# A change to a kernel

A Trainium2 kernel in Tile. Each change is traced through the code before it is run; then its result is given, and at the end why.

## The inputs

From the reference program:

~~~python
D_MODEL = 1024
BATCH = 1
SEQ = 256
DEPTH = 1
HEAD_DIM = 64
N_HEADS_MOBA = 8
N_HEADS_SB = 8
MOBA_WIDTH = N_HEADS_MOBA * HEAD_DIM
SB_WIDTH = N_HEADS_SB * HEAD_DIM
N_BRANCHES = 2
IN_WIDTH = 3 * MOBA_WIDTH + 3 * SB_WIDTH + N_BRANCHES * D_MODEL
MOBA_BLOCK = 256
MOBA_TOPK = 3
MOBA_Q_CHUNK = 16
SB_Q_BLOCK = 128
D_FF = 2816
CONV_WIDTH = 3
REL_BUCKETS = 32
REL_MAX_DIST = 128
NORM_EPS = 1e-6
NEG_INF = -1e30
DEPTH_2 = 2
CHUNK = 64
ROPE_THETA = 10000.0
EPS = 1e-6
Q_BLOCK = 128
DSA_Q_BLOCK = 32
A_HEADS = D_MODEL // (4 * HEAD_DIM)
A_VDIM = 2 * HEAD_DIM
B_HEADS = D_MODEL // (2 * HEAD_DIM)
IDX_HEADS = 8
IDX_DIM = 32
TOPK_MAX = 256
C_HEADS = D_MODEL // HEAD_DIM
C_LEFT_CHUNKS = 8
MAX_REL = 256
REL_TABLE = MAX_REL + CHUNK
MIX_WIDTH = A_HEADS * A_VDIM + B_HEADS * HEAD_DIM
EVEN_PROJ = sum(EVEN_SIZES)
EVEN_SPLITS = [sum(EVEN_SIZES[:i + 1]) for i in range(len(EVEN_SIZES) - 1)]
_drawn_inputs = setup_inputs
def setup_inputs(seed=0):
    out = dict(first_inputs(seed))
    for name, value in second_inputs(seed + 1).items():
        if name != "x":
            out[name + "_2"] = value
    return out
def setup_inputs(seed=0):
    import zlib
    import numpy as np
    out = dict(_drawn_inputs(seed))
    spreads = {}
    factors = {'even_subln_2': 52.358, 'odd_rel_bias_2': 6.353, 'b_conv': 2.82, 'norm_g_2': 3.088}
    for name, (base, spread) in spreads.items():
        noise = np.random.default_rng([zlib.crc32(name.encode()), seed]).standard_normal(out[name].shape)
        drawn = base * np.exp(spread * noise) if base else spread * noise
        out[name] = __import__('jax').numpy.asarray(drawn.astype(out[name].dtype))
    for name, factor in factors.items():
        out[name] = (out[name] * factor).astype(out[name].dtype)
    return out
~~~

## The kernel

This version passes the check below. Parts that the changes do not touch are left out, as marked.

~~~python
import math
from contextlib import ExitStack
import numpy as np
import concourse.bass as bass
import concourse.tile as tile
from concourse import mybir
F32 = mybir.dt.float32
F32R = mybir.dt.float32r
AF = mybir.ActivationFunctionType
ALU = mybir.AluOpType
AX = mybir.AxisListType
S = 256
# ... lines 13 to 31 left out
def u_cols(name, srcs, k=8):
    subs = []
    w = sum(x[2] for x in srcs)
    for i in range(0, k, 2):
        dmas, off = [], 0
        for src, c0, cw in srcs:
            s = src[i * 128:(i + 2) * 128, c0:c0 + cw].rearrange("(a p) n -> p a n", p=128)
            dmas.append((off, cw, w, s))
            off += cw
        subs.append(Sub(dmas, 2 * w, [(i + a, 0, a * w, w) for a in range(2)]))
    return Unit(name, subs)
# ... lines 43 to 48 left out
class Builder:
    def __init__(self, ctx, tc, a, out):
# ... lines 51 to 53 left out
        pp = ctx.enter_context(tc.tile_pool(name="ps", bufs=1, space=bass.MemoryType.PSUM))
# ... lines 55 to 60 left out
        self.F = T([128, NF * 1024], F32, "F")
# ... lines 62 to 68 left out
        self.mod = T([128, 48], F32, "mod")
# ... lines 70 to 72 left out
        self.PS = pp.tile([128, 8, 512], F32, name="PS")
# ... lines 74 to 82 left out
    def f(self, i, n=1):
        return self.F[:, i * 1024:(i + n) * 1024]
    def h(self, i):
        return self.F[:, i * 512:(i + 1) * 512]
    def bank(self, b):
        return self.PS[:, b, :]
# ... lines 89 to 97 left out
    def trbank(self):
        self.trb ^= 1
        return 6 + self.trb
    def split(self, H, L, src, engine="act"):
        nc = self.nc
        if engine == "act":
            nc.scalar.activation(H, src, AF.Copy)
# ... lines 105 to 112 left out
    def issue(self):
        if self.dmapos >= len(self.stream):
            return
        kind, e = self.stream[self.dmapos]
        r = self.raw[self.dmapos % NRAW]
        self.dmapos += 1
        if kind == "ada":
            self.nc.sync.dma_start(r, self.a["w_adaT"][e * 128:(e + 1) * 128, :])
            return
        for off, cw, w, src in e.dmas:
            k = e.n // w
            dst = r[:, :e.n].rearrange("p (a n) -> p a n", a=k)[:, :, off:off + cw]
            self.nc.sync.dma_start(dst, src)
    def prep_one(self):
        kind, e = self.stream[self.pos]
        r = self.raw[self.pos % NRAW]
        self.pos += 1
        if kind == "ada":
            self.nc.vector.tensor_tensor_reduce(r, r, self.cb, 1.0, self.vec[:, V_BADA + e:V_BADA + e + 1],
                                                ALU.mult, ALU.add, self.mod[:, e:e + 1])
# ... lines 133 to 137 left out
    def pump(self, limit=None):
        while self.pos < len(self.stream):
            if self.stream[self.pos][0] == "sub" and self.hl - self.released >= NB:
                break
            if limit is not None:
# ... lines 143 to 146 left out
    def use(self, t, sub, lhs, out, first, last):
# ... lines 148 to 153 left out
        for kt in kts:
            xH, xL = lhs(kt)
            ps = [q for q in sub.parts if q[0] == kt]
            for _, n, off, w in ps:
# ... lines 158 to 162 left out
            for _, n, off, w in ps:
# ... lines 164 to 183 left out
    def tick(self):
# ... lines 185 to 187 left out
        while self.side and self.credit >= 1:
            self.credit -= 1
            self.side.pop(0)()
# ... lines 191 to 194 left out
    def drain(self):
        self.flush_due()
        while self.side:
            self.side.pop(0)()
            self.flush_due()
    def zip_steps(self, units, run):
        n = len(units)
        for i in range(n + 2):
            if i >= 2:
                run(1, units[i - 2])
            if i < n:
                run(0, units[i])
    def rstd(self, ss, out, eps, scale=None):
        nc = self.nc
        tot = self.s1()
        nc.vector.scalar_tensor_tensor(tot, ss[:, 0:1], eps, ss[:, 1:2], op0=ALU.add, op1=ALU.add)
        nc.gpsimd.tensor_tensor(out, tot, self.mhalf[:, 0:1], op=ALU.pow)
    def sumsq_x(self, t):
        nc = self.nc
        ss = self.s1(2)
        for i in range(2):
            nc.scalar.activation(self.junk, self.x[:, t, i * 512:(i + 1) * 512], AF.Square,
                                 scale=1.0 / 32, accum_out=ss[:, i:i + 1])
# ... lines 218 to 220 left out
    def pre_T(self, t, src, g):
        nc = self.nc
        banks = []
        for b in range(2):
            ps = self.bank(self.trbank())
# ... lines 226 to 229 left out
            for c in range(4):
                kt = b * 4 + c
                nc.scalar.activation(self.XT[:, 0, t, kt, :], ps[:, c * 128:(c + 1) * 128], AF.Identity,
                                     scale=g[:, kt:kt + 1])
            for c in range(4):
                kt = b * 4 + c
                nc.vector.scalar_tensor_tensor(self.XT[:, 1, t, kt, :], ps[:, c * 128:(c + 1) * 128],
                                               g[:, kt:kt + 1], self.XT[:, 0, t, kt, :].bitcast(F32),
                                               op0=ALU.mult, op1=ALU.subtract)
# ... lines 239 to 242 left out
    def postnorm2(self, t, banks, half, gslot, yslot):
# ... lines 244 to 247 left out
        def sq(n):
            nc.scalar.activation(self.junk, self.bank(banks[n]), AF.Square, scale=sc, accum_out=ss[:, n:n + 1])
        def mul(n):
            c = slice(n * 512, (n + 1) * 512)
            nc.vector.tensor_tensor(yg[:, c], self.bank(banks[n]), self.f(gslot)[:, c], op=ALU.mult)
# ... lines 253 to 257 left out
        for n in range(2):
            c = slice(n * 512, (n + 1) * 512)
            nc.vector.scalar_tensor_tensor(self.x[:, t, c], yg[:, c], r, self.x[:, t, c], op0=ALU.mult, op1=ALU.add)
    def boundary2(self, t, banks, half, gpre, delay, yslot):
        self.postnorm2(t, banks, half, 0, yslot)
        if gpre is None:
# ... lines 264 to 267 left out
        self.next_pre(t, gpre, delay)
    def next_pre(self, t, gpre, delay):
# ... lines 270 to 272 left out
        self.later(delay, lambda: self.pre_T(t, self.x[:, t, :], g))
        self.prenorm2(t, g)
    def gain(self, src_row):
        self.nc.gpsimd.dma_start(self.f(0), src_row.to_broadcast([128, 1024]))
    def tr_hidden(self, hid, nchunk, slot):
        nc = self.nc
        ps = self.bank(self.trbank())
# ... lines 280 to 290 left out
    def ffn_units(self, name, wg, c0, wu, c1, wd):
        us = []
        for j in range(5):
            us.append(("G", j, u_cols(f"{name}G{j}", [(wg, c0 + j * 512, 512)])))
            us.append(("U", j, u_cols(f"{name}U{j}", [(wu, c1 + j * 512, 512)])))
            if j:
                us.append(("D", j - 1, u_rows(f"{name}D{j - 1}", wd, (j - 1) * 512, 4, (j - 1) * 4)))
        us.append(("T", 5, u_cols(f"{name}T", [(wg, c0 + 2560, 256), (wu, c1 + 2560, 256)])))
        us.append(("D", 4, u_rows(f"{name}D4", wd, 2048, 4, 16)))
        us.append(("D", 5, u_rows(f"{name}D5", wd, 2560, 2, 20)))
        return us
    def ffn2(self, us, grow, half, gpre):
# ... lines 303 to 305 left out
        def run(t, e):
# ... lines 307 to 319 left out
            if kind == "G":
                nc.scalar.activation(sg, ps, AF.Silu, scale=r)
            elif kind == "U":
                nc.vector.scalar_tensor_tensor(hid, ps, r, sg, op0=ALU.mult, op1=ALU.mult)
                self.later(2, lambda: self.tr_hidden(hid, 4, slot))
            else:
                nc.scalar.activation(sg[:, :256], ps[:, :256], AF.Silu, scale=r)
                nc.vector.scalar_tensor_tensor(hid[:, :256], ps[:, 256:], r, sg[:, :256], op0=ALU.mult,
                                               op1=ALU.mult)
                self.later(2, lambda: self.tr_hidden(hid, 2, slot))
        self.zip_steps(us, run)
    def conv(self, t, src, ch, n, ub, out, after=None):
        nc = self.nc
        ps = self.bank(self.trbank())
# ... lines 334 to 340 left out
        nc.scalar.activation(u[:, :, 2:], ps[:, :n * 128].rearrange("p (c s) -> p c s", c=n), AF.Copy)
# ... lines 342 to 344 left out
        for c in range(n):
            o = out[:, c * 128:(c + 1) * 128]
            nc.scalar.activation(o, u[:, c, 2:130], AF.Identity, scale=wc(2, c),
                                 bias=self.vec[:, V_BC + ch + c:V_BC + ch + c + 1])
        for k in (1, 0):
            for c in range(n):
                o = out[:, c * 128:(c + 1) * 128]
                nc.vector.scalar_tensor_tensor(o, u[:, c, k:k + 128], wc(k, c), o, op0=ALU.mult, op1=ALU.add)
    def ffn1(self, us):
        nc = self.nc
        nc.gpsimd.dma_start(self.f(0), self.a["g_final"].to_broadcast([128, 1024]))
        def finish(t, j, n, cv, cg):
            nc.scalar.activation(cg, cg, AF.Gelu_apprx_tanh)
            nc.vector.tensor_tensor(cg, cg, cv, op=ALU.mult)
# ... lines 359 to 361 left out
        def run(t, e):
# ... lines 363 to 372 left out
            ev = self.h(4 + (1 if kind == "U" else 0))
            cv, cg = self.h(6 + t), self.h(8 + t)
            nc.scalar.activation(ev, ps, AF.Copy)
            if kind == "G":
                self.later(1, lambda: self.conv(t, ev, j * 4, 4, self.f(6), cv))
            elif kind == "U":
                def go():
                    self.conv(t, ev, 22 + j * 4, 4, self.f(7), cg)
                    finish(t, j, 4, cv, cg)
                self.later(1, go)
            else:
                def go2():
                    self.conv(t, ev[:, :256], 20, 2, self.f(6), cv[:, :256])
                    self.conv(t, ev[:, 256:], 42, 2, self.f(7), cg[:, :256])
                    finish(t, j, 2, cv[:, :256], cg[:, :256])
                self.later(1, go2)
        self.zip_steps(us, run)
    def boundary_final(self, t, bk):
        nc = self.nc
        tmp = self.f(2 + t)
        for n in range(2):
            nc.vector.tensor_tensor(tmp[:, n * 512:(n + 1) * 512], self.bank(bk[n]),
                                    self.f(1)[:, n * 512:(n + 1) * 512], op=ALU.mult)
        nc.vector.tensor_tensor(self.x[:, t, :], self.x[:, t, :], tmp, op=ALU.add)
# ... lines 397 to 399 left out
        nc.vector.scalar_tensor_tensor(self.x[:, t, :], self.x[:, t, :], r, self.f(0), op0=ALU.mult,
                                       op1=ALU.mult)
        self.next_pre(t, 0, 4)
    def tr_split(self, src, ncol, H, L):
        nc = self.nc
        ps = self.bank(self.trbank())
# ... lines 406 to 411 left out
    def k_views(self, slots):
        return [self.R[s].rearrange("p (c s) -> p c s", c=4) for s in slots]
    def attn_pu(self, t, q, k, v, hs, ocol, bias, mode, lamn=None, dst=None, fslot=1):
# ... lines 415 to 419 left out
        def ps_of(i):
            return self.PS[:, 2 + i % 2, (i // 2) * W:(i // 2 + 1) * W]
# ... lines 422 to 428 left out
        def soft():
            mx = self.s1(4)
            sm = st[0] = self.s1(4)
            for i in (0, 2, 1, 3):
                nc.vector.tensor_tensor_reduce(sf[:, i, :], ps_of(i), bias(i), 1.0, -3.0e38, ALU.add, ALU.max,
                                               mx[:, i:i + 1])
            nc.vector.tensor_scalar(mx, mx, -1.0, None, op0=ALU.mult)
            for i in (0, 2, 1, 3):
                nc.scalar.activation(sf[:, i, :], sf[:, i, :], AF.Exp, bias=mx[:, i:i + 1],
                                     accum_out=sm[:, i:i + 1])
        def comb():
            r = self.s1(4)
            nc.vector.reciprocal(r, st[0])
            for i in (0, 1):
                rl = self.s1()
                nc.vector.tensor_scalar(rl, r[:, 2 * i + 1:2 * i + 2], lamn, None, op0=ALU.mult)
                nc.vector.tensor_scalar(sf[:, 2 * i + 1, :], sf[:, 2 * i + 1, :], rl, None, op0=ALU.mult)
                nc.vector.scalar_tensor_tensor(sf[:, 2 * i, :], sf[:, 2 * i, :], r[:, 2 * i:2 * i + 1],
                                               sf[:, 2 * i + 1, :], op0=ALU.mult, op1=ALU.add)
        def scale():
            r = self.s1(4)
            nc.vector.reciprocal(r, st[0])
            for i in range(4):
                nc.vector.tensor_scalar(sf[:, i, :], sf[:, i, :], r[:, i:i + 1], None, op0=ALU.mult)
# ... lines 453 to 455 left out
        def tr():
            for kt in range(t + 1):
                ps = self.bank(self.trbank())
                for m, i in enumerate(rows):
                    nc.tensor.transpose(ps[:, m * 128:(m + 1) * 128], sf[:, i, kt * 128:(kt + 1) * 128], self.ident)
                R = self.R[10 + (kt if t else self.trb)]
                pt[kt] = R
                self.split(R[:, :nh * 128], R[:, 512:512 + nh * 128], ps[:, :nh * 128])
        def pv_diff():
            o = self.bank(4 + t)
            for m in range(nh):
                oc = ocol + m * 128
                for kt in range(t + 1):
                    R = pt[kt]
                    x = (R[:, m * 128:(m + 1) * 128], R[:, 512 + m * 128:512 + (m + 1) * 128])
                    self.mm3(o[:, oc:oc + 128], x, [y[:, oc:oc + 128] for y in v(kt)], kt == 0, kt == t)
        def pv():
            self.ob ^= 1
            o = self.bank(4 + self.ob)
            for m in range(2):
                oc = ocol + m * 128
                for kt in range(t + 1):
                    R = pt[kt]
                    x = [R[:, i * 512 + m * 256:i * 512 + (m + 1) * 256] for i in range(2)]
                    w = [y[:, oc:oc + 128] for y in v(kt)]
                    self.mm3(o[:, m * 256:(m + 1) * 256], w, x, kt == 0, kt == t)
            o4 = o.rearrange("p (m h s) -> p m h s", m=2, h=2)
            d = dst.rearrange("p (c s) -> p c s", s=128)[:, hs // 2:hs // 2 + 2, :]
            nc.scalar.activation(d[0:64], o4[0:64, :, 0, :], AF.Copy)
            nc.vector.tensor_copy(d[64:128], o4[64:128, :, 1, :])
        if mode == "diff":
            return [qk, lambda: (soft(), comb()), tr, pv_diff]
        return [qk, lambda: (soft(), scale()), tr, pv]
    def pipeline(self, pus):
        out = []
        n = len(pus)
        for i in range(n + 2):
            if i < n:
                out.append(pus[i][0])
            if 0 <= i - 1 < n:
                out.append(pus[i - 1][2])
            if i < n:
                out.append(pus[i][1])
            if 0 <= i - 1 < n:
                out.append(pus[i - 1][3])
        return out
    def o_split(self, t, o, kt0):
        self.split(self.XT[:, 0, t, kt0:kt0 + 4, :], self.XT[:, 1, t, kt0:kt0 + 4, :],
                   o.rearrange("p (c s) -> p c s", c=4))
    def o_T(self, t, o, kt0):
        self.tr_split(o, 4, self.XT[:, 0, t, kt0:kt0 + 4, :], self.XT[:, 1, t, kt0:kt0 + 4, :])
    def split_v(self, ps, r, slot, w=512):
        nc = self.nc
        R = self.R[slot]
        H, L = R[:, :w], R[:, 512:512 + w]
        if r is None:
            self.split(H, L, ps)
        else:
            nc.scalar.activation(H, ps, AF.Identity, scale=r)
            nc.vector.scalar_tensor_tensor(L, ps, r, H.bitcast(F32), op0=ALU.mult, op1=ALU.subtract)
    def v_of(self, slots):
        return lambda kt: (self.R[slots[kt]][:, :512], self.R[slots[kt]][:, 512:])
    def block1(self):
# ... lines 519 to 547 stand in the diff
            for t in range(2):
                bias = lambda i, t=t, g=g: self.f(6 + g).rearrange("p (i w) -> p i w", i=4)[
                    :, i, (0 if t else 128):256]
                pus.append(self.attn_pu(t, qa[t], ka, self.v_of(va), g * 4, g * 256, bias, "soft", dst=oa[t],
                                        fslot=1 + len(pus) % 2))
        tasks = self.pipeline(pus)
# ... lines 554 to 569 stand in the diff
                    self.drain()
                self.split_v(self.bank(b), None, vb[t])
                if t == 1:
                    self.later(1, lambda: self.side.extend(self.sb_tasks(qb, kb, vb)))
            else:
# ... lines 575 to 581 stand in the diff
            for s in (3, 6):
                nc.scalar.activation(self.f(s + t), self.f(s + t), AF.Sigmoid)
        ybk = {0: ((0, 1), (2, 3)), 1: ((4, 5), (0, 1))}
        def runy(t, e):
            kind, u = e
            bk = ybk[t][kind == "ys"]
            slot = (10 if kind == "ya" else 2) + t
            self.mm(t, u, self.lhsR(slot), lambda n: self.bank(bk[n]), 0, 3)
            g = self.f((3 if kind == "ya" else 6) + t)
            for n in range(2):
                gn = g[:, n * 512:(n + 1) * 512]
                nc.vector.tensor_tensor(gn, self.bank(bk[n]), gn, op=ALU.mult)
            if kind == "ys":
                nc.vector.tensor_tensor(g, g, self.f(3 + t), op=ALU.add)
                self.later(3, lambda: (
                    self.tr_split(g[:, :512], 4, self.XT[:, 0, t, 0:4, :], self.XT[:, 1, t, 0:4, :]),
                    self.tr_split(g[:, 512:], 4, self.XT[:, 0, t, 4:8, :], self.XT[:, 1, t, 4:8, :])))
        self.zip_steps([("ya", us["ya"]), ("ys", us["ys"])], runy)
        self.col_to_row(16, self.f(1))
        def runo(t, e):
            kind, u = e
            bk = (2, 3) if t == 0 else (4, 5)
            self.mm(t, u, lhs[t], lambda n: self.bank(bk[n]), 0, 7)
            if kind == "o1":
                self.boundary_mix1(t, bk)
        self.zip_steps([("o0", us["o0"]), ("o1", us["o1"])], runo)
        self.later(6, lambda: self.col_to_row(40, self.f(1)))
        self.ffn1(self.b1f)
    def keep(self, n):
        r = self.kept[:, self.kp:self.kp + n]
        self.kp += n
        return r
    def col_to_row(self, c0, dst):
        nc = self.nc
        for b in range(2):
            ps = self.bank(self.trbank())
            for c in range(4):
                nc.tensor.transpose(ps[:, c * 128:(c + 1) * 128],
                                    self.mod[:, c0 + b * 4 + c:c0 + b * 4 + c + 1].to_broadcast([128, 128]),
                                    self.ident)
            nc.scalar.activation(dst[:, b * 512:(b + 1) * 512], ps, AF.Copy)
    def boundary_mix1(self, t, bk):
        nc = self.nc
        tmp = self.f(3 + t)
        for n in range(2):
            nc.vector.tensor_tensor(tmp[:, n * 512:(n + 1) * 512], self.bank(bk[n]),
                                    self.f(1)[:, n * 512:(n + 1) * 512], op=ALU.mult)
        nc.vector.tensor_tensor(self.x[:, t, :], self.x[:, t, :], tmp, op=ALU.add)
        ss = self.sumsq_x(t)
        r = self.s1()
        self.rstd(ss, r, EPS)
        nc.scalar.activation(tmp, self.x[:, t, :], AF.Identity, scale=r)
        if t == 0:
            nc.vector.scalar_tensor_tensor(self.sc[:, 8:16], self.mod[:, 32:40], 1.0,
                                           self.vec[:, V_GFFN:V_GFFN + 8], op0=ALU.add, op1=ALU.mult)
        def go():
            for b in range(2):
                ps = self.bank(self.trbank())
                for c in range(4):
                    kt = b * 4 + c
                    nc.tensor.transpose(ps[:, c * 128:(c + 1) * 128], tmp[:, kt * 128:(kt + 1) * 128], self.ident)
                m = self.h(12 + t * 2 + b)
                for c in range(4):
                    kt = b * 4 + c
                    nc.vector.tensor_scalar(m[:, c * 128:(c + 1) * 128], ps[:, c * 128:(c + 1) * 128],
                                            self.sc[:, 8 + kt:9 + kt], self.mod[:, 24 + kt:25 + kt], op0=ALU.mult,
                                            op1=ALU.add)
# ... lines 649 to 658 stand in the diff
        if rope is not None:
            rope(ev)
        if kind == "q":
            H, L = self.q_views(slots[t])
        else:
            H, L = [y[:, :, t * 128:(t + 1) * 128] for y in self.k_views(slots)]
        self.later(delay, lambda: self.tr_split(ev, 4, H, L))
    def sb_tasks(self, q, k, v):
        nc = self.nc
        kv = self.k_views(k)
        qv = self.k_views(q)
        z = self.PS[:, 2:4, 0:384]
        A = self.f(1)[:, :768].rearrange("p (h w) -> p h w", h=2)
        sp = self.f(2)[:, :768].rearrange("p (h w) -> p h w", h=2)
        R3 = lambda i: self.R[i][:, :768].rearrange("p (h w) -> p h w", h=2)
        sH, sL, aH, aL = R3(2), R3(3), R3(4), R3(5)
        vv = self.v_of(v)
        def diag(x):
            for c in (0, 256):
                nc.gpsimd.affine_select(out=x[:, :, c:c + 128], in_=x[:, :, c:c + 128], pattern=[[0, 2], [1, 128]],
                                        compare_op=ALU.is_gt, fill=0.0, base=0, channel_multiplier=-1)
        def pu(p):
            def qk():
                for j in range(2):
                    p0 = j * 64
                    o = self.bank(2 + j)
                    for kt, c, w in ((0, 0, 256), (1, 256, 128)):
                        kk = [y[p0:p0 + 64, p, kt * 128:(kt + 1) * 128] for y in kv]
                        self.mm3(o[:, c:c + w], kk, [y[p0:p0 + 64, p, kt * 128:256] for y in qv], kt == 0, False)
            def s1():
                nc.scalar.activation(A, z, AF.Abs)
                nc.scalar.activation(A, A, AF.Exp, scale=-1.0)
                nc.scalar.activation(A, A, AF.Ln, bias=1.0)
                nc.vector.scalar_tensor_tensor(sp, z, 0.0, A, op0=ALU.max, op1=ALU.add)
                diag(sp)
                self.split(sH, sL, sp)
            def acc():
                for j in range(2):
                    o = self.bank(2 + j)
                    for y in (sH, sL):
                        nc.tensor.matmul(o[:, 0:384], lhsT=self.tri, rhs=y[:, j, :], start=False, stop=False,
                                         skip_group_check=True)
                    for y in (sH, sL):
                        nc.tensor.matmul(o[:, 128:256], lhsT=self.ones, rhs=y[:, j, 256:384], start=False,
                                         stop=y is sL, skip_group_check=True)
            def s2():
                nc.scalar.activation(A, z, AF.Exp)
                diag(A)
                self.split(aH, aL, A)
            def pv():
                self.ob ^= 1
                o = self.bank(4 + self.ob)
                o3 = o.rearrange("p (h s) -> p h s", h=2)
                c = p * 128
                w0, w1 = [[y[:, c:c + 128] for y in vv(kt)] for kt in range(2)]
                x0 = [y[:, :, 0:256] for y in (aH, aL)]
                x1 = [y[:, :, 256:384] for y in (aH, aL)]
                self.mm3(o3, w0, x0, True, False)
                self.mm3(o3[:, :, 128:256], w1, x1, False, True)
                d = self.f(5).rearrange("p (t c s) -> p t c s", t=2, c=4)[:, :, p, :]
                o4 = o.rearrange("p (h t s) -> p h t s", h=2, t=2)
                nc.scalar.activation(d[0:64], o4[0:64, 0], AF.Copy)
# ... lines 721 to 738 left out
    def odd(self, us, grow, gpre):
# ... lines 740 to 753 left out
        def pus(half, t):
            out = []
            for g in range(2):
                bias = lambda i, g=g: self.f(6 + g).rearrange("p (i w) -> p i w", i=4)[:, i, (0 if t else 128):256]
                out.append(self.attn_pu(t, q[half][t], k[half], self.v_of(v[half]), g * 4, g * 256, bias, "soft",
                                        dst=o[half][t], fslot=1 + g))
            return out
        def run(t, e):
# ... lines 762 to 764 left out
            if kind == "q":
                if t not in r8:
                    r8[t] = self.keep(1)
                    nc.vector.tensor_scalar(r8[t], rs[t], 0.125, None, op0=ALU.mult)
                self.evac_qk(t, b, "q", q[half], 6 + t, r8[t])
            elif kind == "k":
                self.evac_qk(t, b, "k", k[half], 8 + t, rs[t])
            else:
                if half and t == 0:
                    self.drain()
                self.split_v(self.bank(b), rs[t], v[half][t])
# ... lines 776 to 785 left out
        for half in range(2):
            for kind in "qkv":
                seq.append((kind, half, us[kind + str(half)]))
        self.mixer_tail(seq, run, us, gpre, (4, 1))
    def mixer_tail(self, seq, run, us, gpre, yslots):
        self.zip_steps(seq, run)
        def wo(t):
            bk = (0, 1) if t == 0 else (2, 3)
            for n in ("o0", "o1"):
                self.mm(t, us[n], self.lhsX(t), lambda n: self.bank(bk[n]), 0, 7)
            self.boundary2(t, bk, False, gpre, 6 if t == 0 else 4, yslots[t])
        self.flush_due()
        while len(self.side) > self.left:
            self.side.pop(0)()
# ... lines 800 to 802 left out
    def even(self, us, grow, gpre):
# ... lines 804 to 815 left out
        def rope(t, ev, nh, dim, scr):
            hd = dim // 2
            c0, s0 = (C_COS, C_SIN) if dim == 64 else (C_COS3, C_SIN3)
            co = self.cst[:, c0 + t * dim:c0 + (t + 1) * dim][:, None, :].to_broadcast([128, nh, dim])
            si = self.cst[:, s0 + t * dim:s0 + (t + 1) * dim].rearrange("p (two d) -> p two d", two=2)
            si = si[:, None, :, :].to_broadcast([128, nh, 2, hd])
            e3 = ev.rearrange("p (h d) -> p h d", h=nh)
            e4 = ev.rearrange("p (h two d) -> p h two d", h=nh, two=2)
            s = scr[:, :nh * dim]
            nc.vector.tensor_tensor(s.rearrange("p (h two d) -> p h two d", h=nh, two=2), e4[:, :, ::-1, :], si,
                                    op=ALU.mult)
            nc.vector.tensor_tensor(e3, e3, co, op=ALU.mult)
            nc.vector.tensor_tensor(ev, ev, s, op=ALU.add)
        def idx_evac(t, b):
            xi = self.h(6 + t)[:, :512]
            nc.scalar.activation(xi[:, :296], self.bank(b)[:, :296], AF.Identity, scale=rs[t])
            nc.vector.tensor_scalar(wi[:, t * 8:t * 8 + 8], xi[:, 288:296], 1.0 / 16, None, op0=ALU.mult)
            rope(t, xi[:, :288], 9, 32, self.h(8 + t))
            nc.vector.tensor_copy(xi[:, 288:384].rearrange("p (c d) -> p c d", c=3),
                                  xi[:, 256:288][:, None, :].to_broadcast([128, 3, 32]))
# ... lines 836 to 838 left out
        def score_tasks(t):
# ... lines 840 to 853 left out
            def wsum():
                s = acc[t]
                cmv = self.cm[:, 256 - W:256]
                for hh in range(8):
                    g, c = hh % 4, hh // 4
                    nc.vector.scalar_tensor_tensor(s, rel[:, g, c], wi[:, t * 8 + hh:t * 8 + hh + 1],
                                                   cmv if hh == 0 else s, op0=ALU.mult, op1=ALU.add)
            def top(n):
                for _ in range(n):
# ... lines 863 to 865 left out
            def mask():
                nc.vector.tensor_scalar(acc[t], acc[t], -2.0e38, NEG, op0=ALU.is_gt, op1=ALU.mult)
            return [qk, relu, wsum] + [lambda: top(2)] * 4 + [mask]
        def soft_pus(t):
            out = []
            for g in range(2):
                out.append(self.attn_pu(t, bq[t], bk_, self.v_of(bv), g * 4, g * 256, lambda i: acc[t], "soft",
                                        dst=ob[t], fslot=1 + g))
# ... lines 874 to 881 left out
        def diff_norm(t):
# ... lines 883 to 887 left out
            nc.vector.tensor_scalar(ss, ss, 1.0 / 128, EPS, op0=ALU.mult, op1=ALU.add)
            nc.gpsimd.tensor_tensor(r, ss, self.mhalf, op=ALU.pow)
            for m in range(4):
                nc.vector.scalar_tensor_tensor(oa[t][:, m * 128:(m + 1) * 128], ps[:, m * 128:(m + 1) * 128],
                                               r[:, m:m + 1], self.subln, op0=ALU.mult, op1=ALU.mult)
        def run(t, e):
# ... lines 894 to 897 left out
            rp = lambda ev: rope(t, ev, 8, 64, scr)
            if kind == "i":
                r8[t] = self.keep(1)
                nc.vector.tensor_scalar(r8[t], rs[t], 0.125, None, op0=ALU.mult)
# ... lines 902 to 904 left out
            elif kind in ("bq", "aq"):
                self.evac_qk(t, b, "q", bq if kind == "bq" else aq, 6 + t, r8[t], rp, 3)
            elif kind in ("bk", "ak"):
                self.evac_qk(t, b, "k", bk_ if kind == "bk" else ak, 8 + t, rs[t], rp, 3)
            elif kind == "bv":
                self.split_v(self.bank(b), rs[t], bv[t])
# ... lines 911 to 913 left out
            else:
                if t == 0:
                    self.drain()
                self.split_v(self.bank(b), rs[t], av[t])
                ts = self.pipeline(diff_pus(t)) + [lambda: diff_norm(t)]
                ts += [lambda: self.o_split(t, ob[t], 4), lambda: self.o_T(t, oa[t], 0)]
                self.side.extend(ts)
                self.left = len(ts)
        seq = [(n, us[n]) for n in ("i", "bq", "bk", "bv", "aq", "ak", "av")]
        self.mixer_tail(seq, run, us, gpre, (3, 4))
    def tables(self):
        nc, a = self.nc, self.a
        oh = self.F[0:32, 5 * 1024:5 * 1024 + 384]
        rel = self.F[0:32, 5 * 1024 + 384:5 * 1024 + 392]
        exch = self.F[:, 5 * 1024 + 776:5 * 1024 + 904]
        nc.gpsimd.dma_start(exch, a["exch"])
        nc.gpsimd.dma_start(oh, a["onehot"])
        nc.gpsimd.dma_start(rel, a["rel_biasT"])
        ps = self.PS[0:8, 6, 0:384]
        nc.tensor.matmul(ps, lhsT=rel, rhs=oh, start=True, stop=True)
        rrow = self.F[0:8, 5 * 1024 + 392:5 * 1024 + 776]
        nc.vector.tensor_copy(rrow, ps)
        nc.vector.memset(rrow[:, 256:384], NEG)
        scr = self.dram.tile([8, 384], F32, name="relrows")
        nc.gpsimd.dma_start(scr, rrow)
        for g in range(2):
            fg = self.f(6 + g)
            nc.gpsimd.dma_start(fg.rearrange("p (i w) -> p i w", i=4),
                                bass.AP(tensor=scr.tensor, offset=scr.offset + g * 4 * 384,
                                        ap=[[1, 128], [384, 4], [1, 256]]))
            for i in range(2):
                b = self.bank(self.trbank())
                nc.tensor.matmul(b, lhsT=exch, rhs=fg[:, i * 512:(i + 1) * 512], start=True, stop=True)
                nc.scalar.activation(fg[:, i * 512:(i + 1) * 512], b, AF.Copy)
        nc.vector.tensor_copy(self.tri, self.cst[:, C_TRI:C_TRI + 128])
    def lam(self):
        nc = self.nc
        lam_in, sub_in = self.h(10)[:, 0:256], self.h(10)[:, 256:384]
        nc.gpsimd.dma_start(lam_in, self.a["even_lambda"].to_broadcast([128, 256]))
        nc.gpsimd.dma_start(sub_in, self.a["even_subln"].to_broadcast([128, 128]))
        l2 = self.keep(2)
        for i in range(2):
            nc.vector.tensor_tensor_reduce(lam_in[:, i * 128:i * 128 + 64], lam_in[:, i * 128:i * 128 + 64],
                                           lam_in[:, i * 128 + 64:i * 128 + 128], 1.0, 0.0, ALU.mult, ALU.add,
                                           l2[:, i:i + 1])
        nc.scalar.activation(l2, l2, AF.Exp)
        self.lamn = self.keep(1)
        nc.vector.scalar_tensor_tensor(self.lamn, l2[:, 1:2], -(0.8 - 0.6 * math.exp(-0.3 * 0)), l2[:, 0:1],
                                       op0=ALU.add, op1=ALU.subtract)
        nc.vector.tensor_scalar(self.subln, sub_in, 1.0 - (0.8 - 0.6 * math.exp(0.0)), None, op0=ALU.mult)
    def build(self):
        nc, a = self.nc, self.a
        tc = self.tc
        T = self.ctx.enter_context(tc.tile_pool(name="sb2", bufs=1))
        self.mhalf = T.tile([128, 4], F32, name="mhalf")
        self.kept = T.tile([128, 96], F32, name="kept")
        self.kp = 0
        self.rsb = T.tile([128, 4], F32, name="rsb")
        self.rsi = 0
        self.rs = {}
        self.tail = T.tile([128, 44, 2], F32, name="tail")
        self.subln = T.tile([128, 128], F32, name="subln")
        self.cb = self.f(0)
        w_in = a["w_in"]
# ... lines 978 to 989 stand in the diff
        b1["o1"] = u_rows("o1", a["w_out"], 512, 4, 4)
        self.b1u = b1
        self.b1f = self.ffn_units("f", a["w_up"], 0, a["w_up"], FF, a["w_down"])
        st = self.stream
        def add(u, ada=()):
            for i, s in enumerate(u.subs):
                st.append(("sub", s))
                if i < len(ada):
                    st.append(("ada", ada[i]))
        for kt in range(8):
            st.append(("ada", kt))
# ... lines 1001 to 1008 stand in the diff
        for l in range(2):
            for i in range(2):
                ff[l, i] = self.ffn_units(f"l{l}{i}", a["ffn_wg"][l, i], 0, a["ffn_wu"][l, i], 0, a["ffn_wd"][l, i])
        ew, ow = a["even_w_in"], a["odd_w_in"]
        ev = {"i": u_cols("i", [(ew, 3072, 296)])}
        for i, n in enumerate(("aq", "ak", "av", "bq", "bk", "bv")):
            ev[n] = u_cols(n, [(ew, i * 512, 512)])
        od = {}
        for i, n in enumerate(("q0", "q1", "k0", "k1", "v0", "v1")):
            od[n] = u_cols(n, [(ow, i * 512, 512)])
        for d, w in ((ev, a["even_w_out"]), (od, a["odd_w_out"])):
            d["o0"] = u_rows("o0", w, 0, 4, 0)
            d["o1"] = u_rows("o1", w, 512, 4, 4)
        for l, (d, order) in enumerate(((ev, ("i", "bq", "bk", "bv", "aq", "ak", "av", "o0", "o1")),
                                        (od, ("q0", "k0", "v0", "q1", "k1", "v1", "o0", "o1")))):
            for _, _, u in ff[l, 0]:
                add(u)
            for n in order:
# ... lines 1027 to 1035 stand in the diff
        for _ in range(NRAW):
            self.issue()
        nc.vector.memset(self.mhalf, -0.5)
# ... lines 1039 to 1061 stand in the diff
        self.ffn2(ff[0, 0], row(0, 1), True, 1)
        self.even(ev, row(0, 3), 2)
        self.ffn2(ff[0, 1], row(0, 5), True, 3)
        self.ffn2(ff[1, 0], row(1, 1), True, 4)
        self.odd(od, row(1, 3), 5)
        self.ffn2(ff[1, 1], row(1, 5), True, None)
def _consts():
    c = np.zeros((128, C_N), np.float32)
    c[:, C_ID:C_ID + 128] = np.eye(128, dtype=np.float32)
    i = np.arange(128)
    c[:, C_TRI:C_TRI + 128] = -(i[:, None] >= i[None, :]).astype(np.float32)
    for dim, cc, cs in ((64, C_COS, C_SIN), (32, C_COS3, C_SIN3)):
        inv = np.float32(10000.0) ** (-np.arange(0, dim, 2, dtype=np.float32) / np.float32(dim))
        ang = np.arange(S, dtype=np.float32)[:, None] * inv[None, :].astype(np.float32)
        co, si = np.cos(ang).astype(np.float32), np.sin(ang).astype(np.float32)
        co, si = np.concatenate([co, co], 1), np.concatenate([-si, si], 1)
        for t in range(2):
            c[:, cc + t * dim:cc + (t + 1) * dim] = co[t * 128:(t + 1) * 128]
            c[:, cs + t * dim:cs + (t + 1) * dim] = si[t * 128:(t + 1) * 128]
    oh = np.zeros((32, 384), np.float32)
    for i in range(256):
        n = 255 - i
        if n < 16:
            b = n
        else:
            v = np.log(np.float32(n) / np.float32(16)) / np.float32(math.log(8)) * np.float32(16)
            b = min(16 + int(v), 31)
        oh[b, i] = 1.0
    return c, oh
def _layout(inp):
    g = lambda n: np.asarray(inp[n])
    col = lambda v: np.ascontiguousarray(v.reshape(-1, 128).T)
    ng = g("norm_g_2")
    vecs = [col(g("b_ada")[0]), col(g("g_mix")[0]), col(g("g_ffn")[0])]
    vecs += [col(ng[l, i]) for l in range(2) for i in (0, 2, 4)]
    vecs += [col(g("w_conv")[0, k]) for k in range(3)] + [col(g("b_conv")[0])]
    consts, oh = _consts()
    rel = g("odd_rel_bias_2")[0]
    rel = np.concatenate([rel[:, ::-1], np.zeros((16, 64), rel.dtype)], 1)
    rel = np.lib.stride_tricks.as_strided(rel[:, 128:], (16, 128, 256), (rel.strides[0], -rel.strides[1], rel.strides[1]))
    rel = rel.transpose(1, 0, 2)
    d = {
        "x": g("x")[0], "c": g("c"), "w_adaT": g("w_ada")[0].T, "vecs": np.concatenate(vecs, 1),
        "consts": consts, "onehot": oh, "exch": np.ascontiguousarray(np.eye(128, dtype=np.float32)[::-1]), "rel_biasT": g("rel_bias").T, "odd_rel": rel,
        "w_in": g("w_in")[0], "w_br_moba": g("w_br_moba")[0], "w_br_sb": g("w_br_sb")[0], "w_out": g("w_out")[0],
        "w_up": g("w_up")[0], "w_down": g("w_down")[0], "g_final": g("g_final")[None, :],
        "norm_g": ng.reshape(12, D), "ffn_wg": g("ffn_wg_2"), "ffn_wu": g("ffn_wu_2"), "ffn_wd": g("ffn_wd_2"),
        "even_w_in": g("even_w_in_2")[0], "even_w_out": g("even_w_out_2")[0],
        "even_lambda": g("even_lambda_2")[0].reshape(1, 256), "even_subln": g("even_subln_2")[0][None, :],
        "odd_w_in": g("odd_w_in_2")[0], "odd_w_out": g("odd_w_out_2")[0],
    }
    return {k: np.ascontiguousarray(v) for k, v in d.items()}
def kernel(**inputs):
    import concourse.bacc as bacc
    from concourse.bass_utils import run_bass_kernel_spmd
    nc = bacc.Bacc("TRN2", target_bir_lowering=False, num_devices=1)
    arrays = _layout(inputs)
    a = {k: nc.dram_tensor(k, v.shape, mybir.dt.from_np(v.dtype), kind="ExternalInput").ap()
         for k, v in arrays.items()}
    out = nc.dram_tensor("out_0_dram", (S, D), F32, kind="ExternalOutput").ap()
    with tile.TileContext(nc) as tc, ExitStack() as ctx:
# ... lines 1123 to 1125 left out
~~~

## The check

Each version is built for the chip and then run in the instruction-level simulator with its race detector on. The run must end, and the outputs must be finite and agree with the reference within bounds. A version can fail by a data race, a semaphore race, a deadlock, NaN or inf, wrong values, a read of memory that it has not written, or a refusal by the build. The simulator fills memory that was never written with NaN and refuses most reads of bytes that still belong to an earlier tile. Tile gives a tile its slot at its first write; tiles of one tag take their slots in the order in which the code first writes them, while other ready work may be reordered; a deadlock over slots is found when the kernel is built.

## Change 1, to the kernel above

~~~diff
--- before.py
+++ after.py
@@ -519,29 +519,31 @@
         nc, a = self.nc, self.a
         us = self.b1u
         lhs = [self.lhsX(0), self.lhsX(1)]
-        xhT = [self.f(3).rearrange("p (k s) -> p k s", k=8), self.f(4).rearrange("p (k s) -> p k s", k=8)]
+        xhT = self.f(3, 2).rearrange("p (k t s) -> p k t s", k=8, t=2)
         for kt in range(8):
             self.pump(2)
             s = self.sc[:, kt:kt + 1]
             nc.vector.scalar_tensor_tensor(s, self.mod[:, 8 + kt:9 + kt], 1.0,
                                            self.vec[:, V_GMIX + kt:V_GMIX + kt + 1], op0=ALU.add, op1=ALU.mult)
             tmp = self.h(4 + kt % 2)[:, :256].rearrange("p (t s) -> p t s", t=2)
-            for t in range(2):
-                nc.vector.tensor_scalar(tmp[:, t, :], xhT[t][:, kt, :], s, self.mod[:, kt:kt + 1], op0=ALU.mult,
-                                        op1=ALU.add)
+            nc.scalar.activation(tmp, xhT[:, kt], AF.Identity, scale=s, bias=self.mod[:, kt:kt + 1])
             self.split(self.XT[:, 0, :, kt, :], self.XT[:, 1, :, kt, :], tmp)
             self.pump(2)
             for sub in us["S"][kt].subs:
                 for t in range(2):
                     self.use(t, sub, lhs[t], lambda n, t=t: self.bank(2 * n + t), 0, 7)
+        qa, ka, va = (0, 1), (2, 3), (4, 5)
+        qb, kb, vb = (6, 7), (8, 9), (0, 1)
+        self.evac_qk(0, 0, "q", qa, 6, scale=0.125)
+        self.evac_qk(0, 6, "k", qb, 10, scale=0.125, eng="dve")
+        self.evac_qk(1, 1, "q", qa, 7, scale=0.125)
+        self.evac_qk(1, 7, "k", qb, 11, scale=0.125, eng="dve")
+        for t in range(2):
+            self.evac_qk(t, 2 + t, "k", ka, 8 + t)
+            self.split_v(self.bank(4 + t), None, va[t])
         self.tables()
         self.auto = True
         self.pump()
-        qa, ka, va = (0, 1), (2, 3), (4, 5)
-        for t in range(2):
-            self.evac_qk(t, 0 + t, "q", qa, 6 + t, scale=0.125)
-            self.evac_qk(t, 2 + t, "k", ka, 8 + t)
-            self.split_v(self.bank(4 + t), None, va[t])
         pus = []
         oa = [self.h(10), self.h(11)]
         for g in range(2):
@@ -554,16 +556,13 @@
         for t in range(2):
             tasks.append(lambda t=t: self.split(self.R[10 + t][:, :512], self.R[10 + t][:, 512:], oa[t]))
         self.later(2, lambda: self.side.extend(tasks))
-        qb, kb, vb = (6, 7), (8, 9), (0, 1)
         def run(t, e):
             kind, u = e
             if kind == "vb":
                 pass
             b = self.mmbank()
             self.mm(t, u, lhs[t], lambda n: self.bank(b), 0, 7)
-            if kind == "qb":
-                self.evac_qk(t, b, "k", qb, 6 + t, scale=0.125)
-            elif kind == "kb":
+            if kind == "kb":
                 self.evac_qk(t, b, "k", kb, 8 + t)
             elif kind == "vb":
                 if t == 0:
@@ -575,7 +574,7 @@
                 i = int(kind[1])
                 dst = self.f((3, 6)[i // 2] + t)[:, (i % 2) * 512:(i % 2 + 1) * 512]
                 nc.scalar.activation(dst, self.bank(b), AF.Copy)
-        self.zip_steps([(n, us[n]) for n in ("qb", "kb", "vb", "g0", "g1", "g2", "g3")], run)
+        self.zip_steps([(n, us[n]) for n in ("kb", "vb", "g0", "g1", "g2", "g3")], run)
         self.drain()
         gt = self.f(0)
         for t in range(2):
@@ -649,10 +648,12 @@
                 self.split(self.XT[:, 0, t, b * 4:b * 4 + 4, :], self.XT[:, 1, t, b * 4:b * 4 + 4, :],
                            m.rearrange("p (c s) -> p c s", c=4))
         self.later(5, go)
-    def evac_qk(self, t, b, kind, slots, hslot, r=None, rope=None, delay=1, scale=1.0):
+    def evac_qk(self, t, b, kind, slots, hslot, r=None, rope=None, delay=1, scale=1.0, eng="act"):
         nc = self.nc
         ev = self.h(hslot)
-        if r is None:
+        if eng == "dve":
+            nc.vector.tensor_scalar(ev, self.bank(b), scale, None, op0=ALU.mult)
+        elif r is None:
             nc.scalar.activation(ev, self.bank(b), AF.Copy, scale=scale)
         else:
             nc.scalar.activation(ev, self.bank(b), AF.Identity, scale=r)
@@ -978,12 +979,12 @@
         b1 = {"S": []}
         for kt in range(8):
             subs = []
-            for c0, w in ((0, 1024), (1024, 512)):
+            for c0, w in ((0, 1024), (1024, 1024)):
                 src = w_in[kt * 128:(kt + 1) * 128, c0:c0 + w].rearrange("(a p) n -> p a n", p=128)
                 subs.append(Sub([(0, w, w, src)], w, [(kt, c0 // 512 + i, i * 512, 512) for i in range(w // 512)]))
             b1["S"].append(Unit(f"S{kt}", subs))
-        for i, n in enumerate(("qb", "kb", "vb", "g0", "g1", "g2", "g3")):
-            b1[n] = u_cols(n, [(w_in, 1536 + i * 512, 512)])
+        for i, n in enumerate(("kb", "vb", "g0", "g1", "g2", "g3")):
+            b1[n] = u_cols(n, [(w_in, 2048 + i * 512, 512)])
         b1["ya"] = u_rows("ya", a["w_br_moba"], 0, 4, 0)
         b1["ys"] = u_rows("ys", a["w_br_sb"], 0, 4, 0)
         b1["o0"] = u_rows("o0", a["w_out"], 0, 4, 0)
@@ -1001,8 +1002,8 @@
             st.append(("ada", 8 + kt))
             add(b1["S"][kt])
         ada = list(range(16, 48))
-        for n in ("qb", "kb", "vb", "g0", "g1", "g2", "g3", "ya", "ys", "o0", "o1"):
-            add(b1[n], [ada.pop(0) for _ in range(min(3, len(ada)))])
+        for n in ("kb", "vb", "g0", "g1", "g2", "g3", "ya", "ys", "o0", "o1"):
+            add(b1[n], [ada.pop(0) for _ in range(min(4, len(ada)))])
         for _, _, u in self.b1f:
             add(u)
         ff = {}
@@ -1027,9 +1028,11 @@
                 add(d[n])
             for _, _, u in ff[l, 1]:
                 add(u)
+        crow = self.F[0:1, 7 * 1024:8 * 1024]
+        one = self.F[0:1, 6 * 1024:6 * 1024 + 128]
+        nc.scalar.dma_start(crow, a["c"])
         for t in range(2):
             nc.sync.dma_start(self.x[:, t, :], a["x"][t * 128:(t + 1) * 128, :])
-        nc.sync.dma_start(self.cb, a["c"].to_broadcast([128, 1024]))
         nc.scalar.dma_start(self.ident, a["consts"][:, C_ID:C_ID + 128])
         nc.scalar.dma_start(self.vec, a["vecs"])
         nc.gpsimd.dma_start(self.cst[:, 128:], a["consts"][:, 128:])
@@ -1039,23 +1042,24 @@
         nc.vector.memset(self.ones.bitcast(F32), -1.0)
         nc.vector.memset(self.cm, 0.0)
         nc.vector.memset(self.cm[0:64, 192:256], NEG)
-        nc.scalar.activation(self.cb, self.cb, AF.Silu)
+        nc.vector.memset(one, 1.0)
+        for i in range(2):
+            nc.tensor.matmul(self.bank(i), lhsT=one, rhs=crow[:, i * 512:(i + 1) * 512], start=True, stop=True)
+        xhT = self.f(3, 2).rearrange("p (k t s) -> p k t s", k=8, t=2)
         for t in range(2):
             ss = self.sumsq_x(t)
             r = self.s1()
             self.rstd(ss, r, EPS)
             xh = self.f(1 + t)
             nc.scalar.activation(xh, self.x[:, t, :], AF.Identity, scale=r)
+            if t == 0:
+                nc.scalar.activation(self.cb.rearrange("p (b n) -> p b n", b=2), self.PS[:, 0:2, :], AF.Silu)
             for b in range(2):
-                ps = self.bank(self.trbank())
+                ps = self.bank(2 + 2 * t + b)
                 for c in range(4):
                     nc.tensor.transpose(ps[:, c * 128:(c + 1) * 128],
                                         xh[:, (b * 4 + c) * 128:(b * 4 + c + 1) * 128], self.ident)
-                dst = self.f(3 + t)[:, b * 512:(b + 1) * 512]
-                if b:
-                    nc.vector.tensor_copy(dst, ps)
-                else:
-                    nc.scalar.activation(dst, ps, AF.Copy)
+                nc.scalar.activation(xhT[:, b * 4:b * 4 + 4, t, :], ps.rearrange("p (c s) -> p c s", c=4), AF.Copy)
         self.block1()
         ng = a["norm_g"]
         row = lambda l, i: ng[l * 6 + i:l * 6 + i + 1, :]
~~~

### Trace

1. Hunks in order.
 - `block1` head: `xhT` becomes one view of `self.f(3, 2)`, and the two vector ops become one `nc.scalar.activation`. `use` now reaches n=3, banks 6 and 7. Six evacuations move above `self.tables()`, with two new ones for `qb` into half slots 10 and 11.
 - `run`: the `qb` branch goes, and the `zip_steps` list loses `qb`.
 - `evac_qk`: new `eng="dve"` path.
 - `build`: S subs are (0,1024) and (1024,1024), the column units start at 2048, and ada is dealt four per unit.
 - Preamble: `crow` and `one` in F, a K=1 matmul into banks 0 and 1, Silu from PSUM into `cb`, transposes into banks 2 to 5.

2. Are `crow` and `one` written before they are read? `nc.scalar.dma_start(crow, a["c"])` fills F[0:1, 7168:8192]. `nc.vector.memset(one, 1.0)` fills F[0:1, 6144:6272]. Both precede the matmul. Its shapes are lhsT [1,128], rhs [1,512] and output [128,512], one bank each for i=0 and 1. TensorE reads SBUF and writes PSUM, and each product is c times 1.0. Silu reads `self.PS[:, 0:2, :]`, 1024 fp32 over two banks, on ScalarE, which may read PSUM. `self.cb` is f(0). The first visible reader of `cb` is the ada branch of `prep_one`, reached by the pumps in `block1`, so the write precedes it. This closes.

3. Do the preamble banks overlap? t=0 uses banks 2 and 3; t=1 uses 4 and 5. The destination `xhT[:, b*4:b*4+4, t, :]` has shape [128,4,128], matching `ps` viewed with c=4. For b=1, t=1 it covers k=4..7 and the second 128 of each 256-wide row. All eight k rows and both t halves get written. In `block1`, `xhT[:, kt]` is [128,2,128], the same shape as `tmp`. The scale `s` and the bias column are both [128,1]. The `xh` slots f(1) and f(2) do not meet f(3) and f(4).

4. S matmul banks. Parts carry n = `c0 // 512 + i`: 0,1 for the first sub and 2,3 for the second. Destination `bank(2 * n + t)`: n=0 gives 0,1; n=1 gives 2,3; n=2 gives 4,5; n=3 gives 6,7. The loop calls `pump`, `split` and `use`; none of their printed lines takes a transpose bank. Each bank holds one group over kt=0..7, so no second group's opening matmul clears its bits. Evacuation reads 0/6/1/7, then 2,4,3,5, consistent with `qa`, `qb`, `ka`, `va`.

5. Columns and ada. w_in columns 1536..2047 were `qb` and are now n=3 of S. `kb` starts at 2048, as before. A sub is 1024 wide, as a `u_cols` sub of 2*512 is. Ada entries 16..47 number 32; four each use `kb`, `vb`, `g0`..`g3`, `ya`, `ys`. `u_cols` yields 4 subs for k=8, so all four are inserted. The body of `u_rows` is left out; if `ya` had fewer than 4 subs, some entries would be popped and lost. A row sub of 128x1024 would give 4. This rests on an unseen line and is not counted.

6. `eng="dve"`: `nc.vector.tensor_scalar(ev, self.bank(b), scale, None, op0=ALU.mult)` has one PSUM input and an SBUF output, legal on VectorE. The scale 0.125 is what the old call passed. Kind "k" with `qb` takes `k_views` of R[6] and R[7], as before.

7. Where do the new staging halves live? `h(i)` is F[:, i*512:(i+1)*512], so h(10) is columns 5120..5631 and h(11) is 5632..6143. The reader of `ev` is not immediate: `self.later(delay, lambda: self.tr_split(ev, 4, H, L))` with delay=1. Does anything write columns 5120..6143 before that closure is traced?

8. The next block after the evacuations is `self.tables()`. It writes:
 - `oh` = F[0:32, 5120:5504], in h(10), columns 0..383;
 - `rel` = F[0:32, 5504:5512], in h(10), columns 384..391;
 - `rrow` = F[0:8, 5512:5896], spanning h(10) 392..511 and h(11) 0..263;
 - `exch` = F[:, 5896:6024], in h(11) columns 264..391, all 128 partitions.
 
 So both halves are overwritten.

9. Could the closure run earlier? The body of `later` is left out, as are the first lines of `tick` and `flush_due`. The printed callers of `flush_due` are `drain` and `mixer_tail`; credit is spent in `tick`. Between the evacuation at (0,6) and `tables()` stand only other `evac_qk` calls and `split_v`, whose printed lines neither multiply, drain nor flush. `tables` itself calls `nc.tensor.matmul` directly, not `self.mm`. The delay idiom, with values 1 to 6 elsewhere, marks work held back until later matmul steps; in `run` such steps come only after `tables`. Thus the transpose of h(10) and h(11) is traced after the table writes.

10. Does dependency tracking save it? Tile preserves the order of the code: evacuation write, table write, then transpose read. Nothing races; the transpose simply reads the table bytes. The passing version put these evacuations below `tables()` or in `run`, with `qb` in 6+t, that is f(3) and f(4), clear of f(5).

11. Effect by hand. For t=1, every row of q columns 264..391 becomes a row of `exch`, a single 1.0 in a reversed identity. Columns 264..391 touch heads 4, 5 and 6, for tokens 128..255. For t=0, tokens 0..31 hold one-hot values in columns 0..383. `qb` feeds `sb_tasks` through `qv`, so stick-breaking logits are wrong for half the sequence in those heads, and g and x carry that on.

12. Finite or not? `nc.vector.memset(rrow[:, 256:384], NEG)` lands in h(11) columns 136..263 on partitions 0..7, tokens 128..135. The value of NEG is left out; `cm` carries it into `acc`, which `mask` compares with -2.0e38, so it is likely above that. Large logits give softplus close to z, and `acc` subtracts it, so exp sees about zero or a hugely negative number. A positive rounding residue there could overflow, a lesser chance. All bytes were written, so no unwritten read arises.

13. The `qa` and `ka` evacuations also wait across `tables`, but h(6)..h(9) are columns 3072..5119, below 5120. They survive. `fg` in f(6) and f(7) overwrites only `one` and `crow`, whose matmuls are long traced.

14. Weighing: the certain fault is the table data over `ev` of `qb` before its deferred transpose. The build has no cause to refuse it, and ordering is intact. The forecast is finite but wrong outputs, with NaN from the NEG rows as the second possibility.

Verdict before the run: it gives wrong values (chance of passing: 8 in 100).

### Result

The version produced NaN or inf.

~~~text
NonfiniteError: dt.float32@PS_110_set+1024:[[4096, 128], [512, 2], [1, 384]]_acted has 1204 nonfinite elements, 1.2247721354166665%
~~~

## Trying a fix

Step 8 found it. The message's offset 1024 and [512, 2], [1, 384] are `z`, banks 2 and 3 in `sb_tasks`; its 1204 nonfinite elements fit step 12's `NEG` rows reaching `AF.Exp`. The `qb` staging needs halves outside f(5) until `tr_split` reads them.

~~~diff
--- before.py
+++ after.py
@@ -536,7 +536,7 @@
         qb, kb, vb = (6, 7), (8, 9), (0, 1)
         self.evac_qk(0, 0, "q", qa, 6, scale=0.125)
-        self.evac_qk(0, 6, "k", qb, 10, scale=0.125, eng="dve")
+        self.evac_qk(0, 6, "k", qb, 4, scale=0.125, eng="dve")
         self.evac_qk(1, 1, "q", qa, 7, scale=0.125)
-        self.evac_qk(1, 7, "k", qb, 11, scale=0.125, eng="dve")
+        self.evac_qk(1, 7, "k", qb, 5, scale=0.125, eng="dve")
         for t in range(2):
             self.evac_qk(t, 2 + t, "k", ka, 8 + t)
~~~

Halves 4 and 5 are f(2), last used as `tmp` in the S loop, and `tables` never writes them. The attention that takes f(2) joins `side` at delay 2, after the delay-1 transposes. The risk is in left-out lines: with `qb` gone from `run`, `vb` drains one step earlier, perhaps before the delayed tasks are queued. That is a modest doubt beside a clear cure. Chance of passing: 84 in 100.

The patched version passed the check.

The run confirms that moving the `qb` staging to halves 4 and 5 cures the fault; the patched version was not run on a chip. The early evacuation, its `eng="dve"` path and the wider S subs all stay, and no order is added beyond the reuse of f(2). The run also puts to rest the doubt over the earlier drain at `vb`, without showing the left-out bodies. Which elements overflowed was not tested. The message names the operand `z` and not the function; `AF.Abs` in `s1` reads the same `z`, so that the report comes from `AF.Exp` in `s2` is inferred.

## Why change 1 failed

The deciding rule comes from the code: a staging half must keep its bytes until its deferred reader. In the kernel before the change, `qb` was evacuated in `run`, after `tables()`, into `h(6)` and `h(7)`, both in `f(3)`, so neither the time nor the columns met the scratch of `tables`. A chip would transpose the same table bytes as q and be harmed too; its exact Exp result was not run.

The trace in hindsight. Steps 7 to 10 reached the overwrite; step 12 chose the wrong symptom. It said "`acc` subtracts it", so exp sees "about zero or a hugely negative number", and left overflow to "a positive rounding residue". It assumed the subtraction reaches every element and did not check `diag(sp)`. With `compare_op=ALU.is_gt` and `channel_multiplier=-1`, the diagonal blocks keep only key < query. `tri` sums keys at or after the output's key, so in those blocks every term is zero for key >= query and z stays raw. For tokens 128..135 in the second key block that is 996 elements per head, and a large positive one overflows in `s2` at `nc.scalar.activation(A, z, AF.Exp)`, before `diag(A)` masks it. How the nonfinite elements divide between these and rounding residue was not run.

Step 11 omits the `rrow` columns that step 8 listed, so it names heads 4, 5 and 6 but not 2 and 3, where most of the NEG columns fall. Step 14 ranks NaN or inf second on the basis of step 12. Step 10 also places slots 6+t in f(3) and f(4); `h(6)` and `h(7)` are columns 3072..4095, which is f(3) alone. Its conclusion that they are clear of f(5) still holds.

To carry over. When an evacuation moves ahead of a setup routine, compare its staging columns with that routine's scratch up to the deferred reader. If a mask constant lands in an operand, follow it to each Exp and check whether the mask is applied before or after.
